# A change to a kernel

A Trainium2 kernel in raw Bass. Each change is traced through the code before it is run; then its result is given, and at the end why.

## The inputs

From the reference program:

~~~python
D_MODEL = 1024
BATCH = 1
SEQ = 256
DEPTH = 2
HEAD_DIM = 64
DIL_PAIRS = ((128, 1), (512, 4), (2048, 16))
N_DIL_GROUPS = len(DIL_PAIRS)
DIL_HEADS_PER_GROUP = 4
DIL_HEADS = N_DIL_GROUPS * DIL_HEADS_PER_GROUP
SB_HEADS = 4
DIL_WIDTH = DIL_HEADS * HEAD_DIM
SB_WIDTH = SB_HEADS * HEAD_DIM
DIL_OUT_WIDTH = DIL_HEADS_PER_GROUP * HEAD_DIM
N_BRANCHES = 2
IN_COLS = 3 * DIL_WIDTH + 3 * SB_WIDTH + N_BRANCHES * D_MODEL
D_FF = 2816
CONV_WIDTH = 3
ROPE_THETA = 500000.0
ROPE_DIM = HEAD_DIM // 4
Q_BLOCK = 128
NORM_EPS = 1e-5
MAX_POS_OFFSET = 4096
MASK_VALUE = -1e30
CHUNK = 64
N_MEM = 256
EPS = 1e-6
NEG_INF = -1e30
H_A = 8
DH_A = 64
D_LAT = 128
H_IDX = 8
DH_IDX = 64
TOPK_MAX = 256
H_B = 4
DH_B = 64
H_C = 16
H_C_KV = 2
G_C = H_C // H_C_KV
DH_C = 64
WINDOW = 128
WIN_CHUNKS = WINDOW // CHUNK
BAND = (WIN_CHUNKS + 1) * CHUNK
H_X = 4
DH_X = 64
D_FF_2 = 4 * D_MODEL
N_BUCKETS = 32
MAX_DIST = 1024
H_BIAS = H_A + H_B + H_C
N_EVEN = (DEPTH + 1) // 2
N_ODD = DEPTH // 2
def setup_inputs(seed=0):
    out = dict(first_inputs(seed))
    for name, value in second_inputs(seed + 1).items():
        if name != "x":
            out[name + "_2"] = value
    return out
def setup_inputs(seed=0):
    import zlib
    import numpy as np
    out = dict(_drawn_inputs(seed))
    spreads = {}
    factors = {'od_sinks_2': 8.0}
    for name, (base, spread) in spreads.items():
        noise = np.random.default_rng([zlib.crc32(name.encode()), seed]).standard_normal(out[name].shape)
        drawn = base * np.exp(spread * noise) if base else spread * noise
        out[name] = __import__('jax').numpy.asarray(drawn.astype(out[name].dtype))
    for name, factor in factors.items():
        out[name] = (out[name] * factor).astype(out[name].dtype)
    return out
~~~

## The kernel

This version passes the check below. Parts that the changes do not touch are left out, as marked.

~~~python
from contextlib import ExitStack
import concourse.bass as bass
import numpy as np
from concourse import mybir
F32 = mybir.dt.float32
F32R = mybir.dt.float32r
BF16 = mybir.dt.bfloat16
I32 = mybir.dt.int32
ALU = mybir.AluOpType
ACT = mybir.ActivationFunctionType
AX = mybir.AxisListType
P = 128
TT = 2
SEQ = TT * P
D = 1024
KD = D // P
DEPTH = 2
HD = 64
DIL = (1, 4, 16)
DIL_WINDOW = (128, 512, 2048)
NG, HG = 3, 4
QKV1 = 3072
GC = 256
NGC = 2 * D // GC
FF1 = 2816
FB = 256
NFB = FF1 // FB
FF2 = 4096
MB = 256
NMB = FF2 // MB
EV_COLS = 2760
OD_COLS = 1280
HA, HB, HC, HX = 8, 4, 16, 4
TOPK = 64
IN2_ORDER = ((1, 2, 0, 3, 4, 5), (0, 2, 1))
EVEN_GROUPS = {9: [("qi", 0), ("qi", 1)], 10: [("ki",), ("uk",)], 11: [("idx", 0, 0), ("idx", 0, 1)], 12: [("idx", 0, 2), ("idx", 0, 3)],
               13: [("ck",), ("qkb", 0)], 14: [("idx", 1, 0), ("qa", 0)], 15: [("idx", 1, 1), ("qa", 1)], 16: [("idx", 1, 2)],
               17: [("idx", 1, 3), ("qkb", 1)], 18: [("qkb", 2), ("ka", 0)], 19: [("ka", 1), ("va", 0)], 20: [("va", 1)], 99: [("qkb", 3)]}
ODD_GROUPS = {5: [("qk2", 0)], 6: [("qk2", 1)], 9: [("qk2", 4)], 99: [("qk2", 2), ("qk2", 3)]}
O2_GROUPS = (2, 3, 0, 1), (0, 1, 2, 3)
O2_CHUNKS = (KD // 2, 0), (0, KD // 2)
NBUCKET = 32
NBIAS = HA + HB + HC
ODD_NORMS = (23, 26)
# ... lines 45 to 52 stand in the diff
PB_AT = 1
WIDE_LAG, PAIR_LAG = 2, 2
BIG = 1e30
SENTINEL = -3e38
SCALE = HD ** -0.5
EPS1, EPS2 = 1e-5, 1e-6
LAM_INIT = 0.8 - 0.6
TWO_PI = 2.0 * np.pi
PI_HI, PI_MID = 6.28125, float(np.float32(TWO_PI - 6.28125))
PI_LO = float(np.float32(TWO_PI - 6.28125 - np.float64(np.float32(TWO_PI - 6.28125))))
ROUND = 12582912.0
CH = 2048
RAW = 3
HALF = CH // 2
HL = 4
C_ID, C_ONE, C_TRI, C_SBM, C_ADM, C_HOT, C_INV = 0, 128, 256, 384, 768, 1024, 1536
C_COLS = 1544
M_COLS = 3 * P + 3 * SEQ
BAND_SKEW = 16
BAND_LOADS = P // BAND_SKEW
BAND_W = 512
PITCH = 512
def shape_constants():
    c = np.zeros((P, C_COLS), np.float32)
    i = np.arange(P)
    c[:, C_ID:C_ID + P] = np.eye(P)
    c[:, C_ONE:C_ONE + P] = 1.0
    c[:, C_TRI:C_TRI + P] = i[:, None] >= i[None, :]
    q = np.arange(SEQ)
    c[:, C_SBM:C_SBM + SEQ] = BIG * (i[:, None] >= q[None, :])
    c[:, C_SBM + SEQ:C_SBM + SEQ + P] = BIG * (i[:, None] >= i[None, :])
    c[:64, C_ADM + 192:C_ADM + 256] = -BIG
    r = np.arange(383)
# ... lines 86 to 94 left out
    for qt in range(TT):
# ... lines 96 to 125 left out
def build_network(nc, a, out):
# ... lines 127 to 171 left out
    for l in range(DEPTH):
        even = l % 2 == 0
# ... lines 174 to 178 left out
        w, cols = (a["ev_w_in_2"][0], EV_COLS) if even else (a["od_w_in_2"][0], OD_COLS)
        for j in IN2_ORDER[l % 2]:
            plan.job(("in2", l, j), wide(w, 512 * j, min(512, cols - 512 * j)))
        for keys in (EVEN_GROUPS if even else ODD_GROUPS).values():
# ... lines 183 to 186 left out
        w = a["ev_w_out_2"][0] if even else a["od_w_out_2"][0]
# ... lines 188 to 229 left out
    with ExitStack() as ctx:
# ... lines 231 to 243 left out
        proj = sb("proj", [P, TT, QKV1])
# ... lines 245 to 247 left out
        o_nat = sb("o_nat", [P, TT, D])
# ... lines 249 to 261 left out
        ps = ctx.enter_context(nc.psum_tensor("ps", [P, 8, 512], F32))
# ... lines 263 to 287 left out
        gain_rows = o_nat[0:GAIN_ROWS - 2, 0, :]
# ... lines 289 to 319 left out
        pe_out = sem("pe_out")
# ... lines 321 to 323 left out
        ev_act = sem("ev_act")
# ... lines 325 to 391 left out
        sink_exp = sem("sink_exp")
        block = ctx.enter_context(nc.Block())
        def yb(tt, c):
            return 2 * tt + c % 2
        def in2_banks(l, p):
            late = (((4, (6, 2)), (5, (7, 3))), ((1, (1, 6)), (2, (7, 3))))[l % 2]
            return dict(late).get(p, (yb(0, p), yb(1, p)))
        def yxb(tt, c):
            return ((2, 3), (0, 1))[tt][c]
        def y2b(tt, c):
            return 6 * c + tt
        def unit(qt, slot, w, parts, bias, pv, o_bank, o_col, sel_mask=None):
            return dict(qt=qt, slot=slot, w=w, parts=parts, bias=bias, pv=pv, o_bank=o_bank, o_col=o_col, sel=sel_mask)
        def half(i):
            return 64 * (i % 2)
        def dilated_units():
            us = []
            for qt in range(TT):
                nk = P * (qt + 1)
                for h in range(HG):
                    parts, pv = [], []
                    for g in range(NG):
                        i = g * HG + h
                        b = half(i)
                        parts.append((g * nk, nk, qT[b:b + 64, i // 2, qt * P:qt * P + P], qT[b:b + 64, 6 + i // 2, 0:nk]))
                        pv += [proj[:, s, 1536 + i * HD:1536 + i * HD + HD] for s in range(qt + 1)]
                    at = (0, 3 * P)[qt]
                    us.append(unit(qt, h, 3 * nk, parts, dil_mask[:, at:at + 3 * nk], pv, 6, (qt * HG + h) * HD))
            return us
        def head_unit(qt, q, k, nk_of, bias, v, slot, o, masked):
            nk = nk_of(qt)
            return unit(qt, slot, nk, [(0, nk, q(qt), k(nk))], bias(qt, nk), [v(s) for s in range(nk // P)], *o(qt),
# ... lines 424 to 429 stand in the diff
            return lambda qt, nk: band[:, h, SEQ - nk:SEQ]
        def even_heads():
            hs = []
            for i in range(2 * HB):
# ... lines 434 to 440 stand in the diff
            for i in range(HA):
# ... lines 442 to 448 stand in the diff
            for i in range(HC):
                b, kv = half(i), i // 8
                hs.append((lambda qt, i=i, b=b: qT[b:b + 64, i // 2, qt * P:qt * P + P],
                           lambda nk, kv=kv, b=b: qT[b:b + 64, 8 + kv, 0:nk], causal, band_of(i),
                           lambda s, kv=kv: proj[:, s, 1152 + HD * kv:1152 + HD * kv + HD], i, out_at(HD * i), False))
            return hs
        def cross_heads():
            hs = []
            for i in range(HX):
                b = half(i)
                hs.append((lambda qt, i=i, b=b: qT[b:b + 64, i // 2, qt * P:qt * P + P],
                           lambda nk, i=i, b=b: qT[b:b + 64, 2 + i // 2, 0:nk], lambda qt: SEQ, lambda qt, nk: None,
                           lambda s, i=i: kvn[:, s, 256 + HD * i:256 + HD * i + HD], i, lambda qt, i=i: (6 + qt, HD * i), False))
            return hs
        stages = []
        for l in range(DEPTH):
            stages.append((("dil", l), dilated_units()))
        for l in range(DEPTH):
            if l % 2 == 0:
                heads = even_heads() + dsa_heads()
            else:
                heads = odd_heads()
            us = [head_unit(qt, *h) for j in range(0, len(heads), 2) for qt in range(TT) for h in heads[j:j + 2]]
            stages.append((("even" if l % 2 == 0 else "odd", l), us))
            stages.append((("cross", l), [head_unit(qt, *h) for qt in range(TT) for h in cross_heads()]))
        first_unit, n_units = {}, 0
        units_of = {}
        for k, us in stages:
            for d in us:
                d["wide"] = us[-1]["w"] > SEQ
                d["deep"] = k[0] == "cross"
                d["joint"] = k[0] == "even" and d["slot"] < 2 * HB
# ... lines 481 to 484 left out
        for k, us in stages:
            for i, d in enumerate(us):
                if d["wide"]:
                    eng = ("dve", "act")[i % 2]
                elif k[0] == "even":
# ... lines 490 to 494 left out
        n_joint = 2 * HB * TT // 2
# ... lines 496 to 499 left out
        for key in [k for l in range(DEPTH) for k in (("mix", l), ("ffn", l))] + [("final", 0)] + \
# ... lines 501 to 507 left out
        def wait_product(eng, key, tt, c=1):
            if c == 0 and key in by_columns:
                eng.wait_ge(cols_out, TT * by_columns.index(key) + tt + 1)
# ... lines 511 to 531 left out
        def evs_act2(l, what, j=0):
# ... lines 533 to 536 left out
            place = IN2_ORDER[l % 2].index(j) if what == "in2" else 0
# ... lines 538 to 558 left out
        def scores_of(u, d):
            if d["wide"]:
                return ps[:, 2 * (u % 2):2 * (u % 2) + 2, :].rearrange("p b n -> p (b n)")[:, 0:d["w"]]
            if d["deep"]:
                return ps[:, u % 4, 0:d["w"]]
            return ps[:, u % 2, 0:d["w"]]
        def scores_pair(u):
            return ps[:, u % 4:u % 4 + 2, 0:SEQ]
        def turned(u, d):
            if d["wide"]:
                return ps[:, 4:6, :].rearrange("p b n -> p (b n)")[:, 0:d["w"]]
            at = d["w"] * (u % 2)
            return ps[:, 4 + u // 2 % 2, at:at + d["w"]]
        def pair_width(d):
            return d["w"] if d["joint"] else 2 * d["w"]
        def turned_pair(u, d):
            return ps[:, 4 + u // 2 % 2, 0:pair_width(d)]
        def values_of(u, d, pair=False):
            if d["wide"]:
                at = 3072 + 768 * (u % 2)
                return work[:, at:at + d["w"]]
            at = 3072 + 512 * (u // 2 % 3)
            if pair:
                return work[:, at:at + pair_width(d)]
            at += d["w"] * (u % 2)
            return work[:, at:at + d["w"]]
        def bank_of(key):
            if key[0] == "qk2" and key[2] in (2, 3):
                return {2: 7, 3: 3}[key[2]]
            if key[0] == "qkx" and key[2] == 2:
                return 5
            if key[0] == "ox":
                return key[2]
# ... lines 592 to 598 stand in the diff
        def group_ready(eng, key):
            eng.wait_ge(pe_grp, plan.groups[key] + 1)
        @block.sync
        def _(sp):
            sp.dma_start(ident, a["cst"][:, C_ID:C_ID + P]).then_inc(ident_in, 16)
            x_src = a["x"][0].rearrange("(t p) d -> p t d", p=P)
            first = plan.chunks[0][2][0][2]
            kh, h = KD // 4, HALF
            sp.dma_start(x[:, :, 0:512], x_src[:, :, 0:512]).then_inc(x_in, 16)
            sp.dma_start(raw[:, 0, 0:h].rearrange("p (k n) -> p k n", k=kh), first[:, 0:kh, :]).then_inc(first_half_in, 16)
            sp.dma_start(x[:, :, 512:D], x_src[:, :, 512:D]).then_inc(x_rest_in, 16)
            sp.dma_start(raw[:, 0, h:CH].rearrange("p (k n) -> p k n", k=kh), first[:, kh:2 * kh, :]).then_inc(landed[0], 16)
            for n in range(1, NCH):
                kc, cols, srcs = plan.chunks[n]
                if n == RAW:
                    sp.dma_start(cst[:, P:], a["cst"][:, P:]).then_inc(cst_in, 16)
                    sp.dma_start(conv_rows[0:6, :], a["conv_w"].rearrange("l i d -> (l i) d")).then_inc(rows_in, 16)
                    sp.dma_start(conv_rows[6:8, :], a["conv_b"]).then_inc(rows_in, 16)
                    sp.dma_start(work[0:NBUCKET, 3840:3840 + NBIAS], a["rel_bias_table_2"]).then_inc(rows_in, 16)
                    sp.dma_start(gain_rows[0:2, :], a["norm_ffn"]).then_inc(rows_in, 16)
                    sp.dma_start(gain_rows[2:14, :], a["norm_g_2"].rearrange("l i d -> (l i) d")).then_inc(rows_in, 16)
                    sp.dma_start(gain_rows[14:16, :], a["xa_mem_norm_2"]).then_inc(rows_in, 16)
                    sp.dma_start(gain_rows[16:17, :], a["norm_final"].unsqueeze(0)).then_inc(rows_in, 16)
                    sp.dma_start(pos_i[:], a["positions"].rearrange("a (t p) -> p (a t)", p=P),
                                 allow_slow_non_contiguous=True).then_inc(pos_in, 16)
                if n >= RAW:
                    sp.wait_ge(hi_done, 2 * (n - RAW + 1))
                    sp.wait_ge(lo_done, 2 * (n - RAW + 1))
                dst = raw[:, n % RAW, 0:kc * cols].rearrange("p (k n) -> p k n", k=kc)
                for c0, w, src in srcs:
                    sp.dma_start(dst[:, :, c0:c0 + w], src).then_inc(landed[n % RAW], 16)
            out_dst = out[0].rearrange("(t p) d -> p t d", p=P)
            for c in range(2):
# ... lines 632 to 635 left out
        def _(pool):
# ... lines 637 to 658 left out
            for l in range(DEPTH):
# ... lines 660 to 670 left out
                if l == DEPTH - 1:
                    pool.wait_ge(pe_grp, plan.groups["mix", l, 3] + 1)
                    pool.dma_start(o_nat[:], a["mem_2"][0].rearrange("(t p) d -> p t d", p=P)).then_inc(mem_in, 16)
# ... lines 674 to 676 left out
                for b in range(NFB):
# ... lines 678 to 682 left out
                    if l == DEPTH - 1 and 1 <= b <= BAND_LOADS:
                        pool.wait_ge(ulo, g)
                        band_load(0, HA + HB, b - 1)
# ... lines 686 to 700 left out
            for l in range(DEPTH):
# ... lines 702 to 705 left out
                if l % 2 == 0:
                    root(("ckv", l), 2)
                    parts = [[o_nat[:, qt, c0:c0 + 512].rearrange("p (h d) -> p h d", d=P) for c0 in (512, 0)] for qt in range(TT)]
# ... lines 709 to 712 left out
                    total, r = small[:, 2:2 + TT, 0:HB], small[:, 4:4 + TT, 0:HB]
                    nc.gpsimd.tensor_tensor(r, total, small[:, 0, 0:TT * HB].rearrange("p (t h) -> p t h", t=TT), ALU.pow).then_inc(diff_step, 1)
                    pool.wait_ge(diff_step, l // 2 + 1)
                    for qt, (o, t) in enumerate(parts):
                        nc.gpsimd.tensor_tensor(o, o, r[:, qt].unsqueeze(2).to_broadcast([P, HB, P]), ALU.mult).then_inc(diff_ready, 1)
                for k, key in enumerate(("y2", "yx", "ym")):
                    if key == "ym" and l + 1 < DEPTH:
                        pool.dma_start(o_nat[:], a["mem_2"][0].rearrange("(t p) d -> p t d", p=P)).then_inc(mem_in, 16)
                        for i in range(BAND_LOADS):
                            pool.wait_ge(m_lo, NMB * l + i + 4)
                            band_load(HA + HB, HC, i)
# ... lines 724 to 735 left out
        def _(pe):
# ... lines 737 to 851 left out
            def spare(n, bank):
                for _ in range(n):
                    nc.tensor.matmul(ps[:, bank, :], ident_b[:], ident_b[:].unsqueeze(1).to_broadcast([P, 4, P]), start=True, stop=True)
            def stream(tag, l, src, ready, gs=(0, 1, 2, 3), spares=(0, 0, 0), ahead=2):
                turned, waited = [0], [0]
                def turn_to(i):
                    while turned[0] <= min(i, 3):
                        t = turned[0]
                        if t == 0 and spares[0]:
                            spare(spares[0], spares[2])
# ... lines 862 to 866 left out
                def need(i):
                    while waited[0] <= i:
                        turn_to(waited[0] + ahead - 1)
                        if waited[0] == 0 and spares[1]:
                            spare(spares[1], spares[2])
                        pe.wait_ge(grp_dve, plan.by_number[plan.groups[tag, l, gs[waited[0]]]][2])
                        waited[0] += 1
                return dict(turn_to=turn_to, need=need, place=gs.index, ahead=ahead)
# ... lines 875 to 957 left out
            def memory_stream(l):
                return stream("mem", l, o_nat, lambda h: pe.wait_ge(mem_in, 16 * (l + 1)))
# ... lines 960 to 962 left out
            spare(2, 0)
# ... lines 964 to 983 left out
            for l in range(DEPTH):
                def turn_qk(g):
                    c0 = 2 * P * g if g < 6 else 2304 + 2 * P * (g - 6)
                    turn_blocks(("qk1", l, g), [proj[:, tt, c0 + b * P:c0 + (b + 1) * P] for b in range(2) for tt in range(TT)])
# ... lines 988 to 1027 left out
                for h in range(HG):
                    pe.wait_ge(sb_att, HG * l + h + 1)
                    att = sba(h)
                    v = [proj[:, s, 2816 + h * HD:2816 + (h + 1) * HD] for s in range(TT)]
                    nc.tensor.matmul(ps[:, 6, h * HD:(h + 1) * HD], att[:, 0:P], v[0], start=True, stop=True)
                    at = (HG + h) * HD
                    nc.tensor.matmul(ps[:, 6, at:at + HD], att[:, P:SEQ], v[0], start=True, stop=False)
                    nc.tensor.matmul(ps[:, 6, at:at + HD], att[:, SEQ:384], v[1], start=False, stop=True).then_inc(sb_o, 1)
                def turn_branch(g):
                    c0 = 512 * ("a", "b").index(g)
                    turn_blocks(("y1", l, g), [o_nat[:, tt, c0 + b * P:c0 + (b + 1) * P] for b in range(2) for tt in range(TT)])
# ... lines 1039 to 1060 left out
                sm = stream("mix", l, o_nat, lambda h: pe.wait_ge(mixed, 4 * l + 2 * h + 2), ahead=1)
# ... lines 1062 to 1094 left out
            for l in range(DEPTH):
                even = l % 2 == 0
# ... lines 1097 to 1100 left out
                cols = EV_COLS if even else OD_COLS
                order = IN2_ORDER[l % 2]
                def blocks_of(c0):
                    return [proj[:, tt, c0 + b * P:c0 + (b + 1) * P] for b in range(2) for tt in range(TT)]
                def taken(*k):
                    pe.wait_ge(grp_act, plan.by_number[plan.groups[(k[0], l) + k[1:]]][1])
                def even_group(k):
# ... lines 1108 to 1114 left out
                    elif k[0] == "ck":
                        pe.wait_ge(c_ready, 2)
                        turn_blocks(key, [proj[:, tt, 512:640] for tt in range(TT)])
# ... lines 1118 to 1142 left out
                            mm = nc.tensor.matmul(bank[:, b * SEQ:(b + 1) * SEQ], ukT[:, 2 * k[1] + b, :], kicT[:, 1, :], start=True, stop=True)
                        mm.then_inc(pe_grp, 1)
                    else:
                        bank = group_bank(key)
                        nc.tensor.matmul(bank, kicT[:, 1, k[1] * P:k[1] * P + P], uv, start=True, stop=True).then_inc(pe_grp, 1)
                def odd_group(k):
                    g = k[1]
                    if g < 4:
                        pe.wait_ge(ev_act, evs_act2(l, "in2", g // 2))
                        turn_blocks(("qk2", l, g), blocks_of(2 * P * g))
                    else:
                        pe.wait_ge(kdup_ready, 2)
                        turn_blocks(("qk2", l, g), [kdup2(tt, kv) for kv in range(2) for tt in range(TT)])
                def groups_at(s):
                    for k in (EVEN_GROUPS if even else ODD_GROUPS).get(s, ()):
                        (even_group if even else odd_group)(k)
                def in2_half(p, h):
                    j = order[p]
                    banks = in2_banks(l, p)
                    c, half_of = divmod(h, 2)
                    n = min(512, cols - 512 * j)
                    half_chunk(plan.jobs["in2", l, j][c], half_of, mhi, mlo, c * (KD // 2), [[(0, n, banks[tt])] for tt in range(TT)],
                               c == 0, c == 1, sx if p == 0 else None)
                last = len(order) - 1
                for s in range(4 * last + (0 if even else 2)):
                    p, h = divmod(s, 4)
                    if h == 0 and p >= 2:
                        pe.wait_ge(ev_act, evs_act2(l, "in2", order[p - 2]))
                    groups_at(s)
                    in2_half(p, h)
                if even:
                    groups_at(4 * last)
# ... lines 1175 to 1187 stand in the diff
                        if i in EVEN_TURNS:
                            so["turn_to"](EVEN_TURNS.index(i))
                    so = stream("o2", l, o_nat, lambda h: pe.wait_ge(o_ready, o_counts["dsa", l]) if h else pe.wait_ge(diff_ready, TT * (l // 2 + 1)),
                                O2_GROUPS[0])
                    attention(("even", l), even_waits)
                else:
                    so = stream("o2", l, o_nat, lambda h: pe.wait_ge(o_ready, o_counts[("odd a", "odd b")[h], l]), O2_GROUPS[1])
                    pe.wait_ge(grp_dve, plan.by_number[plan.groups["qk2", l, 4]][2])
                    taken("qk2", 1)
                    def odd_waits(i):
                        if i in (0, 2):
                            in2_half(last, 2 + i // 2)
                        if i == 8:
                            groups_at(99)
                        if i + 1 == HC:
                            pe.wait_ge(grp_dve, plan.by_number[plan.groups["qk2", l, 2]][2])
                            taken("qk2", 3)
                        if i in ODD_TURNS:
                            so["turn_to"](ODD_TURNS.index(i))
                    attention(("odd", l), odd_waits)
                wide_job(("out2", l, 0), mhi, mlo, [y2b(0, 0), y2b(1, 0)], stream=so, ks=O2_CHUNKS[l % 2])
                wide_job(("out2", l, 1), mhi, mlo, [y2b(0, 1), y2b(1, 1)], ks=O2_CHUNKS[l % 2])
                sxx = stream("xx", l, x, x_half(x_count("y2", l)))
                memory_half(l, "k", 0, 2)
                sxx["turn_to"](1)
                memory_half(l, "k", 1, 2, middle=lambda: sxx["turn_to"](2))
                sxx["turn_to"](3)
                def query(tt, gs):
                    n = plan.jobs["wq", l][0]
                    for g in gs:
                        m = 2 * n + g // 2
                        if tt == 0:
# ... lines 1220 to 1236 left out
                def turn_query(tt):
                    pe.wait_ge((q0_ready, q1_ready)[tt], l + 1)
                    turn_blocks(("qkx", l, 1 + tt), [proj[:, tt, b * P:(b + 1) * P] for b in range(2)])
# ... lines 1240 to 1256 left out
                def turn_cross(tt):
                    pe.wait_ge(o_ready, o_counts["cross", l] - 1 + tt)
                    turn_blocks(("ox", l, tt), [o_nat[:, tt, b * P:(b + 1) * P] for b in range(2)])
                def first_up():
# ... lines 1261 to 1270 left out
                    spare(2, 7)
# ... lines 1272 to 1339 left out
        def _(act):
# ... lines 1341 to 1369 left out
            def stream_hi(tag, l, hi, row=None, gs=range(4), col=None):
                for g in gs:
# ... lines 1372 to 1374 left out
                    if col is not None:
                        nc.scalar.activation(hi[:, 2 * g:2 * g + 2, :], two(bank), ACT.Copy, scale=col).then_inc(grp_act, 1)
# ... lines 1377 to 1382 left out
            def take(key, dst, scale=1.0, cols=512, func=ACT.Copy):
                group_ready(act, key)
                bank = ps[:, bank_of(key), 0:cols]
                nc.scalar.activation(dst, bank, func, scale=scale).then_inc(grp_act, 1)
            def blocks(t, b0, n=2):
                return t[:, b0:b0 + n, :].rearrange("p b n -> p (b n)")
            def attention(key, each=None):
                us, u0 = units_of[key], first_unit[key]
                n, wide_units = len(us), us[-1]["wide"]
                slots = 2 if wide_units else 4
                def exponents(i):
                    u, d = u0 + i, us[i]
                    act.wait_ge(at_t, u + 1)
                    if u >= slots:
                        act.wait_ge(at_x, u - slots + 1)
                    s = d["slot"]
                    nc.scalar.activation(step_of(1536, u, d), step_of(0, u, d), ACT.Exp, scale=-1.0,
                                         bias=low[:, d["qt"], s:s + 1], accum_out=den[:, d["qt"], s:s + 1]).then_inc(at_e, 1)
                if wide_units:
                    for i in range(n + WIDE_LAG):
                        if each:
                            each(i)
                        if i < n:
                            exponents(i)
                        j = i - WIDE_LAG
                        if j >= 0 and copied_by[u0 + j][0] == "act":
                            act.wait_ge(at_x, u0 + j + 1)
                            if u0 + j >= 2:
                                act.wait_ge(at_o, u0 + j - 1)
                            nc.scalar.copy(values_of(u0 + j, us[j]), turned(u0 + j, us[j])).then_inc(at_ya, 1)
                    return
                for i in range(0, n + 2 * PAIR_LAG, 2):
# ... lines 1415 to 1428 stand in the diff
            def memory_hi(l, n0):
                split_half(n0 + 1)
                stream_hi("mem", l, ahi, row=gain_row["mem", l], gs=(0, 1))
                split_half(n0 + 3)
                stream_hi("mem", l, ahi, row=gain_row["mem", l], gs=(2, 3))
            def memory_product(l, which, bank):
                act.wait_ge(rstd_ready, rs_count["mem", l])
                product(("kv", l, which), 1)
                c0 = 256 * ("k", "v").index(which)
                for tt in range(TT):
                    nc.scalar.activation(kvn[:, tt, c0:c0 + 256], ps[:, bank, 256 * tt:256 * tt + 256], ACT.Copy,
                                         scale=rstd[:, NORM["mem", l], tt:tt + 1]).then_inc(ev_act, 1)
            act.dma_start(first_rows, a["norm_mix"]).then_inc(gains_in, 16)
            act.wait_ge(ident_in, 16)
            nc.scalar.copy(ident_b[:], ident).then_inc(ident_b_ready, 1)
            group_ready(act, "gains")
            nc.scalar.copy(gains[:, :, 0:2], ps[:, bank_of("gains"), 0:2 * KD].rearrange("p (k r) -> p k r", k=KD)).then_inc(grp_act, 1)
            act.wait_ge(grp_act, plan.by_number[plan.groups["gains"]][1])
            def take_conv():
                group_ready(act, "conv")
                bank = ps[:, bank_of("conv"), :]
                nc.scalar.copy(conv[:].rearrange("p k r -> p (k r)"), bank[:, 0:GAINS_AT])
                nc.scalar.copy(gains[:, :, 2:GAIN_ROWS], bank[:, GAINS_AT:GAINS_AT + KD * (GAIN_ROWS - 2)].rearrange("p (k r) -> p k r", k=KD)
                               ).then_inc(grp_act, 1)
                group_ready(act, "bias")
                nc.scalar.activation(band_rows, ps[0:NBIAS, 4 + plan.groups["bias"] % 2, :], ACT.Copy, scale=-1.0).then_inc(grp_act, 1)
            for l in range(DEPTH):
                m0 = 2 * plan.jobs["in1", l, 0][0]
                for g in range(4):
                    if l == 0 or g >= 2:
                        stream_hi("x1", l, ahi, row=gain_row["x1", l], gs=(g,))
                    split_half(m0 + (g if g < 2 else g + 2))
# ... lines 1461 to 1463 left out
                for j in range(QKV1 // 512):
                    split_half(2 * plan.jobs["in1", l, j][-1] + 4)
                    scaled(("in1", l, j), ("x1", l), lambda tt: proj[:, tt, 512 * j:512 * j + 512], 512, [yb(0, j), yb(1, j)])
# ... lines 1467 to 1549 left out
            for l in range(DEPTH):
                even = l % 2 == 0
# ... lines 1552 to 1561 left out
                cols = EV_COLS if even else OD_COLS
                order = IN2_ORDER[l % 2]
                def in2_out(j):
                    n = min(512, cols - 512 * j)
                    scaled(("in2", l, j), ("x2", l), lambda tt: proj[:, tt, 512 * j:512 * j + n], n, in2_banks(l, order.index(j)))
                def even_take(k):
# ... lines 1568 to 1577 left out
                        nc.scalar.activation(dst, src, ACT.Relu).then_inc(grp_act, 1)
                    elif k[0] == "qi":
                        take(key, blocks(qiT, 2 * k[1]))
                    elif k[0] == "ki":
                        take(key, kicT[:, 0, :], cols=SEQ)
                    elif k[0] == "ck":
                        take(key, kicT[:, 1, :], cols=SEQ)
                    elif k[0] == "qkb":
                        take(key, blocks(qT, 2 * k[1]), scale=-SCALE if k[1] < 2 else 1.0)
                    elif k[0] == "qa":
                        take(key, blocks(qT, 8 + 2 * k[1]), scale=-SCALE)
                    elif k[0] == "uk":
                        take(key, blocks(ukT, 0, 4))
                    elif k[0] == "ka":
                        take(key, blocks(qT, 12 + 2 * k[1]))
                    else:
                        take(key, proj[:, k[1], 0:512])
                def odd_take(k):
                    if k[1] % 2:
                        take(("qk2", l, k[1]), blocks(qT, 2 * k[1]), scale=-SCALE)
                n0 = 2 * plan.jobs["in2", l, order[0]][0]
                last = 4 * (len(order) - 1)
                def takes_at(s):
                    for k in (EVEN_GROUPS if even else ODD_GROUPS).get(s, ()):
                        (even_take if even else odd_take)(k)
                for s in range(last + (1 if even else 2)):
                    if s == 4 and l == 0:
                        split_half(n0 + 7)
                    if s % 4 == 0 and s:
                        in2_out(order[s // 4 - 1])
                    split_half(n0 + min(s + 3, last + 3))
                    takes_at(s)
                split_half(n0 + last + 3)
# ... lines 1611 to 1617 stand in the diff
                if even:
                    act.wait_ge(lam_arg, 2)
                    act.wait_ge(sub_ready, 1)
                    nc.scalar.activation(small[:, 7, 0:2], small[:, 6, 0:2], ACT.Exp).then_inc(lam_exp, 1)
                    n0 = 2 * plan.jobs["out2", l, 0][0]
                    def even_between(i):
                        last_product(i)
                        if i in EVEN_SPLITS:
                            split_half(n0 + EVEN_SPLITS[i])
                        if i == 34:
                            stream_hi("o2", l, mhi, gs=(2,), col=sub_col)
                    attention(("even", l), each=even_between)
                else:
                    def sink_share(part):
                        heads = slice(8 * part, 8 * part + 8)
                        for qt in range(TT):
                            act.wait_ge(sink_arg, 2 * part + qt + 1)
                            nc.scalar.activation(small[:, 12 + qt, heads], small[:, 14 + qt, heads], ACT.Exp).then_inc(sink_exp, 1)
                    n0 = 2 * plan.jobs["out2", l, 0][0]
                    def odd_between(i):
                        last_product(i)
                        if i == 18:
                            sink_share(0)
                        if i in ODD_SPLITS:
                            split_half(n0 + 2 + ODD_SPLITS.index(i))
                        if i == 34:
                            stream_hi("o2", l, mhi, gs=(0,))
                    split_half(n0 + 1)
                    attention(("odd", l), each=odd_between)
                    sink_share(1)
                g0, g1, g2, g3 = O2_GROUPS[l % 2]
                n0 = 2 * plan.jobs["out2", l, 0][0]
                split_half(n0)
                stream_hi("o2", l, mhi, gs=(g1,), col=sub_col if even else None)
# ... lines 1652 to 1669 left out
                nc.scalar.activation(proj[:, 0, 0:256], ps[:, 6, 0:256], ACT.Copy, scale=rstd[:, NORM["xx", l], 0:1]).then_inc(q0_ready, 1)
# ... lines 1671 to 1734 left out
        def _(dve):
# ... lines 1736 to 1763 left out
            def stream_lo(tag, l, hi, lo, row=None, gs=range(4), col=None):
                for g in gs:
# ... lines 1766 to 1769 left out
                    if col is not None:
                        nc.vector.scalar_tensor_tensor(out=lo[:, at, :], in0=two(bank), scalar=col, in1=hi[:, at, :].bitcast(F32),
# ... lines 1772 to 1850 left out
            def norm_out(key, first, n, dst, ended, sums=True, outputs=True):
                us, u0 = units_of[key], first_unit[key]
                d = us[first]
                qt, s, bank, col = d["qt"], d["slot"], d["o_bank"], d["o_col"]
# ... lines 1855 to 1861 left out
                if outputs:
                    nc.vector.tensor_tensor(dst, ps[:, bank, col:col + n * HD].rearrange("p (h d) -> p h d", d=HD),
                                            r.unsqueeze(2).to_broadcast([P, n, HD]), ALU.mult).then_inc(o_ready, 1)
            def heads_of(t, tt, c0, n, d=HD):
                return t[:, tt, c0:c0 + n * d].rearrange("p (h d) -> p h d", d=d)
# ... lines 1867 to 1871 left out
            def memory_squares(l):
                dve.wait_ge(mem_in, 16 * (l + 1))
                squares(("mem", l), lambda tt: o_nat[:, tt, :], D, junk=junk2)
# ... lines 1875 to 1898 left out
            for l in range(DEPTH):
# ... lines 1900 to 1927 left out
                for j in range(QKV1 // 512):
                    split_half(2 * plan.jobs["in1", l, j][-1] + 5)
                    if j == 2:
                        dve.wait_ge(ev_act, evs_act(l, 2))
                        dve.wait_ge(trig_done, 1)
                        qk = proj[:, :, 0:1536].rearrange("p t (h d) -> p t h d", d=HD)
# ... lines 1934 to 1964 left out
                for tt in range(TT):
                    nc.vector.tensor_copy(o_nat[:, tt, 512:768], ps[:, 6, SEQ * tt:SEQ * (tt + 1)]).then_inc(o_ready, 1)
# ... lines 1967 to 1979 left out
                for qt in range(TT):
                    norm_out(("dil", l), HG * qt, HG, heads_of(o_nat, qt, 0, HG), TT * HG)
# ... lines 1982 to 1985 left out
                def gate_a(c, n):
                    for tt in range(TT):
                        product(("pa", l), tt, c)
                        o = o_nat[:, tt, 512 * c:512 * c + 512]
                        n = mark(nc.vector.tensor_tensor(o, ps[:, 4 + 2 * c + tt, :], gates[:, tt, 512 * c:512 * c + 512], ALU.mult))
                    after(n)
                    for tt in range(TT):
                        o = o_nat[:, tt, 512 * c:512 * c + 512]
# ... lines 1994 to 2142 left out
            for l in range(DEPTH):
                even = l % 2 == 0
# ... lines 2145 to 2169 left out
                nc.vector.memset(band[0:64, 0:(HA + HB) if even else HC, 192:256], BIG)
                if not even:
                    nc.vector.memset(band[64:128, 0:HC, 0:64], BIG)
                def latent_sums():
                    dve.wait_ge(ev_act, evs_act2(l, "in2", 2))
                    kd = kdup[:, 0:256].rearrange("p (t i d) -> p t i d", t=TT, i=2)
                    nc.vector.tensor_copy(kd, proj[:, :, 1152:1216].unsqueeze(2).to_broadcast([P, TT, 2, HD])).then_inc(kdup_ready, 1)
                    squares(("ckv", l), lambda tt: proj[:, tt, 512:640], P)
                def latent_out():
                    dve.wait_ge(misc_in, 16 * 4)
                    dve.wait_ge(rstd_ready, rs_count["ckv", l])
                    for tt in range(TT):
                        c = proj[:, tt, 512:640]
# ... lines 2183 to 2193 left out
                def index_sum(qt, g):
# ... lines 2195 to 2198 left out
                    for i in range(2):
                        h = 4 * (g // 2) + g % 2 + 2 * i
                        ins = nc.vector.scalar_tensor_tensor(out=cand[qt][:, 0:nk], in0=relu_i[:, t % 2, i * SEQ:i * SEQ + nk],
                                                             scalar=proj[:, qt, 1216 + h:1217 + h], in1=adm if h == 0 else cand[qt][:, 0:nk],
# ... lines 2203 to 2217 left out
                def odd_keys():
                    dve.wait_ge(ev_act, evs_act2(l, "in2", 2))
                    kd = kdup.rearrange("p (t k i d) -> p t k i d", t=TT, k=2, i=2)
                    for tt in range(TT):
                        ins = nc.vector.tensor_copy(kd[:, tt], proj[:, tt, 1024:1152].rearrange("p (k d) -> p k d", d=HD).unsqueeze(2)
                                                    .to_broadcast([P, 2, 2, HD]))
# ... lines 2224 to 2235 left out
                        latent_out()
                    if s == 10:
                        lambda_sums()
                    if s in (11, 12):
                        index_sum(0, 2 * (s - 11))
                        index_sum(0, 2 * (s - 11) + 1)
                    if 13 <= s <= 15:
                        top_rounds(0, (0, 3, 6)[s - 13], (3, 6, 8)[s - 13])
                    if 15 <= s <= 18:
                        index_sum(1, s - 15)
                    if s >= 18:
                        top_rounds(1, (0, 3, 6)[s - 18], (3, 6, 8)[s - 18])
                def odd_step(s):
                    if s == 5:
                        qk2_take(0)
                    if s == 8:
                        odd_keys()
                    if s == 9:
                        qk2_take(4)
                last = 4 * (len(order) - 1)
                for s in range(last + (1 if even else 2)):
                    if even:
                        split_half(n0 + min(s + 3, last + 3))
                        even_step(s)
                    else:
                        odd_step(s)
                        split_half(n0 + min(s + 3, last + 3))
                split_half(n0 + last + 3)
                if even:
                    nlam = small[:, 7, 2:3]
                    n0 = 2 * plan.jobs["out2", l, 0][0]
                    def diff_out(qt):
# ... lines 2268 to 2274 stand in the diff
                            dve.wait_ge(lam_exp, 1)
                            link(nc.vector.tensor_tensor(nlam, small[:, 7, 1:2], small[:, 7, 0:1], ALU.subtract))
                            link(nc.vector.tensor_scalar(nlam, nlam, -LAM_INIT, None, ALU.add))
                        if i in EVEN_LOWS:
                            split_half(n0 + EVEN_LOWS[i])
                        if i in DIFF_OUTS:
                            diff_out(DIFF_OUTS.index(i))
                        if i in DIFF_SUMS:
                            qt = DIFF_SUMS.index(i)
                            dve.wait_ge(diff_sq, TT * (l // 2) + qt + 1)
                            total = small[:, 2 + qt, 0:HB]
                            link(nc.vector.tensor_reduce(total, heads_of(o_nat, qt, 0, HB, P), AX.X, ALU.add))
                            nc.vector.tensor_scalar(total, total, P * EPS2, None, ALU.add).then_inc(diff_sum, 1)
                        if i == 34:
                            stream_lo("o2", l, mhi, mlo, gs=(2,), col=sub_col)
                    attention(("even", l), each=even_between)
                else:
                    def odd_norm(qt, part, sums=True, outputs=True):
                        norm_out(("odd", l), 16 * part + 2 * qt, 8, heads_of(o_nat, qt, 512 * part, 8), 16 * (part + 1), sums, outputs)
                    def sink_args(part):
                        heads = slice(8 * part, 8 * part + 8)
                        dve.wait_ge(at_t, first_unit["odd", l] + 16 * (part + 1))
                        for qt in range(TT):
                            nc.vector.tensor_tensor(small[:, 14 + qt, heads], low[:, qt, heads], nsink[:, heads], ALU.subtract).then_inc(sink_arg, 1)
                    def odd_between(i):
                        if i == 10:
                            qk2_take(2)
                        if i == 16:
                            sink_args(0)
                        if i == 20:
                            dve.wait_ge(sink_exp, TT)
                            for qt in range(TT):
                                odd_norm(qt, 0, outputs=False)
                        if i in ODD_NORMS:
                            odd_norm(ODD_NORMS.index(i), 0, sums=False)
                        if i == 32:
                            sink_args(1)
                        if i in ODD_LOWS:
                            split_half(n0 + 1 + ODD_LOWS.index(i))
# ... lines 2314 to 2320 left out
                if even:
                    stream_lo("o2", l, mhi, mlo, gs=(g1,), col=sub_col)
                    for qt in range(TT):
                        norm_out(("even", l), 4 * HB + 2 * qt, HA, heads_of(o_nat, qt, 0, HA), 4 * HB + 2 * HA)
# ... lines 2325 to 2353 left out
                    nc.vector.tensor_reduce(low[:, d["qt"], d["slot"]:d["slot"] + 2], scores_pair(u), AX.X, ALU.min).then_inc(at_t, 2)
# ... lines 2355 to 2359 left out
                def query_out():
                    dve.wait_ge(rstd_ready, rs_count["xx", l])
                    wait_turned(dve, plan.jobs["wq", l][0])
                    nc.vector.tensor_scalar(proj[:, 1, 0:256], ps[:, 7, 0:256], rstd[:, NORM["xx", l], 1:2], None, ALU.mult).then_inc(q1_ready, 1)
# ... lines 2364 to 2406 left out
                norm_out(("cross", l), 0, HX, heads_of(o_nat, 0, 0, HX), HX)
                split_half(n0 + 14)
                cross_lo(0)
                norm_out(("cross", l), HX, HX, heads_of(o_nat, 1, 0, HX), TT * HX)
# ... lines 2411 to 2480 left out
~~~

## The check

Each version is built for the chip and then run in the instruction-level simulator with its race detector on. The run must end, and the outputs must be finite and agree with the reference within bounds. A version can fail by a data race, a semaphore race, a deadlock, NaN or inf, wrong values, a read of memory that it has not written, or a refusal by the build. The simulator fills memory that was never written with NaN and refuses most reads of bytes that still belong to an earlier tile.

## Change 1, to the kernel above

~~~diff
--- before.py
+++ after.py
@@ -45,8 +45,10 @@
 ODD_TURNS = (31, 33)
 ODD_SPLITS = (2, 8)
 ODD_LOWS = (1, 3, 9)
-EVEN_SPLITS = {2: 1, 4: 2, 6: 3}
-EVEN_LOWS = {3: 1, 5: 2, 7: 3}
+EVEN_FILL = (0, 2, 4, 6)
+EVEN_SPARES = range(8, 17, 2)
+EVEN_SPLITS = {2: 0, 26: 1, 30: 2}
+EVEN_LOWS = {3: 0, 27: 1, 31: 2}
 DIFF_OUTS = (21, 23)
 DIFF_SUMS = (23, 25)
 EVEN_TURNS = (33, 35)
@@ -424,6 +426,8 @@
                         sel[:, (0, P)[qt]:(0, P)[qt] + nk] if masked else None)
         def out_at(col):
             return lambda qt: ((6, 2)[qt] + col // 512, col % 512)
+        def out_beside(col):
+            return lambda qt: ((7, 3)[qt], col)
         def causal(qt):
             return P * (qt + 1)
         def band_of(h):
@@ -434,7 +438,7 @@
                 b = half(i)
                 hs.append((lambda qt, i=i, b=b: qT[b:b + 64, i // 2, qt * P:qt * P + P],
                            lambda nk, i=i, b=b: qT[b:b + 64, 4 + i // 2, 0:nk], causal, band_of(HA + i // 2),
-                           lambda s, i=i: proj[:, s, 2248 + P * (i // 2):2248 + P * (i // 2) + P], i, lambda qt, i=i: ((7, 3)[qt], P * (i // 2)), False))
+                           lambda s, i=i: proj[:, s, 2248 + P * (i // 2):2248 + P * (i // 2) + P], i, out_at(P * (i // 2)), False))
             return hs
         def dsa_heads():
             hs = []
@@ -442,7 +446,7 @@
                 b = half(i)
                 hs.append((lambda qt, i=i, b=b: qT[b:b + 64, 8 + i // 2, qt * P:qt * P + P],
                            lambda nk, i=i, b=b: qT[b:b + 64, 12 + i // 2, 0:nk], causal, band_of(i),
-                           lambda s, i=i: proj[:, s, HD * i:HD * i + HD], 2 * HB + i, out_at(HD * i), True))
+                           lambda s, i=i: proj[:, s, HD * i:HD * i + HD], 2 * HB + i, out_beside(HD * i), True))
             return hs
         def odd_heads():
             hs = []
@@ -592,7 +596,7 @@
             if key[0] == "o2" and key[1] % 2 and key[2] < 2:
                 return (6, 2)[key[2]]
             if key[0] == "o2" and key[1] % 2 == 0 and key[2] >= 2:
-                return (7, 3)[key[2] - 2]
+                return (6, 2)[key[2] - 2]
             if key[0] == "xm":
                 return (4, 5, 2, 3)[key[3]]
             return 4 + plan.groups[key] % 2
@@ -1175,13 +1179,15 @@
                     pe.wait_ge(ev_act, evs_act2(l, "in2", order[-3]))
                     taken("qkb", 2)
                     def even_waits(i):
-                        if i < 4:
-                            in2_half(last, i)
+                        if i in EVEN_FILL:
+                            in2_half(last, EVEN_FILL.index(i))
+                        if i in EVEN_SPARES:
+                            spare(1, 3)
                         if i == 0:
                             groups_at(99)
-                        if i == 1:
+                        if i == 7:
                             taken("qkb", 3)
-                        if i == 5:
+                        if i == 13:
                             pe.wait_ge(ev_act, evs_act2(l, "in2", order[-1]))
                         if i + 1 == 4 * HB:
                             pe.wait_ge(sel_ready, TT)
@@ -1415,14 +1421,14 @@
                     if each:
                         each(i)
                         each(i + 1)
-                    if i < n:
-                        exponents(i)
-                        exponents(i + 1)
                     j = i - 2 * PAIR_LAG
                     if j >= 0 and copied_by[u0 + j][0] == "act":
                         act.wait_ge(at_x, u0 + j + 2)
                         act.wait_ge(at_o, u0 + j - 4)
                         nc.scalar.copy(values_of(u0 + j, us[j], True), turned_pair(u0 + j, us[j])).then_inc(at_ya, 1)
+                    if i < n:
+                        exponents(i)
+                        exponents(i + 1)
             def spread_row(key, l):
                 act.wait_ge(row_out, row_at(key, l))
                 nc.scalar.copy(rstd_row, ps[:, 0, 0:SEQ]).then_inc(row_ready, 1)
@@ -1611,7 +1617,7 @@
                 def last_product(i):
                     if i == 1 and even:
                         takes_at(99)
-                    if i == 5:
+                    if i == (8 if even else 5):
                         in2_out(order[-1])
                     if i == 11 and not even:
                         takes_at(99)
@@ -2268,7 +2274,7 @@
                         dve.wait_ge(at_o, first_unit["even", l] + 4 * HB - 2 + 2 * qt)
                         r, total = (t[:, qt, 0:2 * HB].rearrange("p (h m) -> p h m", m=2)[:, :, 0] for t in (rden, den))
                         link(nc.vector.reciprocal(r, total))
-                        nc.vector.tensor_tensor(heads_of(o_nat, qt, 512, HB, P), ps[:, (7, 3)[qt], :].rearrange("p (h d) -> p h d", d=P),
+                        nc.vector.tensor_tensor(heads_of(o_nat, qt, 512, HB, P), ps[:, (6, 2)[qt], :].rearrange("p (h d) -> p h d", d=P),
                                                 r.unsqueeze(2).to_broadcast([P, HB, P]), ALU.mult).then_inc(diff_taken, 1)
                     def even_between(i):
                         if i == 0:
~~~

### Trace

1. The hunks, in order.
 - Constants: `EVEN_FILL = (0, 2, 4, 6)` and `EVEN_SPARES = range(8, 17, 2)` are new. `EVEN_SPLITS` and `EVEN_LOWS` get new places and start at half 0.
 - `out_beside` is new: banks (7, 3).
 - `even_heads` output moves from banks (7, 3) to `out_at`, banks (6, 2).
 - `dsa_heads` output moves from (6, 2) to (7, 3).
 - `bank_of` for the even `o2` groups 2 and 3 moves to (6, 2).
 - PE `even_waits`: halves of the last in2 job go to i = 0, 2, 4, 6; `spare(1, 3)` is added; the `qkb` 3 wait moves from 1 to 7; the `ev_act` wait moves from 5 to 13.
 - ACT pair loop: the value copy now comes before the exponents.
 - ACT `last_product`: in2_out moves from 5 to 8 for even layers.
 - DVE `diff_out` reads banks (6, 2).

2. Unit numbering. `even_heads() + dsa_heads()` gives 8 + 8 heads, walked in pairs with qt inside. Units 0 and 1 are heads 0 and 1 at qt 0, units 2 and 3 the same heads at qt 1, and units 8 to 11 are heads 4 and 5. Units 0 to 15 are differential and 16 to 31 are dsa, so n = 32. ACT walks i = 0, 2, ..., 34 and copies values of `j = i - 2 * PAIR_LAG`, or i - 4. The PE's own attention loop is left out.

3. Output columns. `out_at(P * (i // 2))` reaches at most 384 + 128 = 512, so `col // 512` is 0 and the banks are exactly 6 and 2. `out_beside(HD * i)` reaches 448 + 64 = 512. `diff_out` reads (6, 2), `norm_out` takes its bank from `d["o_bank"]`, and the transposes of `o2` groups 2 and 3 land in (6, 2) only behind `diff_ready`. Both sides of the swap use the same numbers.

4. Does the move to banks 6 and 2 meet an undrained projection? `in2_banks` with l even gives position 4 (j = 4) banks (6, 2) and position 5 (j = 5) banks (7, 3). ACT drains j = 4 at s = 20, through `in2_out(order[s // 4 - 1])`, before it enters attention. Unit 0's exponent follows on that same queue, and the Trainium skill calls ScalarE's queue strict FIFO. A value product needs that exponent's result, so it comes after the drain.

5. Is the value operand ready with the `ev_act` wait at 13? Heads 0 to 3 read `proj` columns 2248 to 2503, which belong to j = 4, covered by step 4. Heads 4 and 5 read 2504 to 2631, crossing into j = 5 at 2560; their first unit is 8. If the PE uses the lag that ACT shows, unit 8's value product is in pair 12, after the callbacks for 12 and 13. The wait at 13 fits that; the PE order itself is unseen.

6. `qkb` 3 writes `qT` blocks 6 and 7, keys of heads 4 and up, first needed by unit 8's scores. The wait at 7 precedes pair 8, and also a score issued one pair ahead after callback 7.

7. Now the spares. The function is `nc.tensor.matmul(ps[:, bank, :], ident_b[:], ..., start=True, stop=True)`: 128 partitions, 4 × 128 = 512 fp32 columns, all of bank 3. The callbacks fire at i = 8, 10, 12, 14 and 16. Who owns bank 3 then?
 - At i = 0, 2, 4, 6 the PE runs `in2_half(last, 0..3)`. In `half_chunk` the target is `[[(0, n, banks[tt])] ...]` with banks (7, 3): tt = 1 accumulates in bank 3, columns 0 to 199, since 2760 - 2560 = 200. The last of it is issued at i = 6.
 - The reader is ACT: `if i == (8 if even else 5): in2_out(order[-1])`, which scales banks 7 and 3 into `proj`, tt = 1 from bank 3.
 - The PE's wait for that reader is `if i == 13: pe.wait_ge(ev_act, evs_act2(l, "in2", order[-1]))`.
 So the spares at 8, 10 and 12 are issued after the product is written and before the wait that says it was read.

8. Could another chain close this? By PE callback 8 the PE must have been made to wait for ACT's callback 8. The waits printed in `even_waits` before it are `qkb` 3, taken by `takes_at(99)` at ACT i = 1, which is too early. The other link is `at_e`. ACT issues in2_out in callback 8, after exponents 6 and 7 and before exponents 8 and 9, so only a PE wait on exponent 8 or later covers it. With scores one pair ahead and transposes of the current pair, PE pair 6 waits for exponents 6 and 7 at most; with transposes lagging a pair, it waits for 4 and 5. In both layouts callback 8 comes before unit 8's transpose, so the first spare is uncovered. The body of the PE `attention` is left out, so this part is inferred, but the placements of the other waits agree with it.

9. The consequence. The spare at 8 has `start=True`, so it overwrites columns 0 to 199 of bank 3 with identity products while ACT may not have read them, or is reading them. The Trainium skill says that a TensorE write and a ScalarE read in one bank and quadrant at the same time is a `PSUM_COLLISION`, and that the hardware does not arbitrate. If the spare wins, `proj[128:256, 2560:2760]` gets identity values: the differential values of tt = 1 would be wrong too. The unordered pair comes first.

10. Spares at 14 and 16 lie after the wait at 13. The first dsa value product into bank 3 is of unit 18, pair 22 on the same lag, later than i = 16. Those two do no harm.

11. The ACT swap: copy j waits `at_x` for transposes of units j and j + 1, and `at_o` of u0 + j - 4, both for older units than exponents i and i + 1. No cycle shows. The delayed in2_out at ACT 8 waits for PE callback 6, which needs only earlier exponents; PE 13 then waits for ACT 8. No circular wait shows.

12. The splits: half 0 of out2 is prepared at ACT 2 and DVE 3. With `HL = 4` it would take the slot of the last in2 job's half 0, used by PE at i = 0. Halves 1 and 2 come at 26 to 31, after the in2 halves end at 6. `split_half`'s body is left out, but nothing printed conflicts.

13. Weighing. The bank swap, the later waits and the reordered copy close. The spare at i = 8 into bank 3 has no printed order against ACT's read of the last in2 product, and the `ev_act` wait that would give it stands at 13. Wrong values would follow only on some timings, after the race. The forecast is a data race on PSUM bank 3; the doubt is the unseen placement of the callback in the PE loop.

Verdict before the run: it fails with a data race (chance of passing: 17 in 100).

### Result

The version failed with a data race.

~~~text
PsumBankConflict: PSUM bank conflict (core 0): Activation READ(ps) and the earlier PE WRITE(ps) both use PSUM bank 3, partitions 0-31, and nothing orders them: the earlier instruction is PE instruction #4507 and engine Activation is only synchronized with PE instructions through #4501.
Prior Instruction I-6020 :  PE Matmult out=[dt.float32@ps_set+1536:[[4096, 128], [1, 512]]] in=[dt.bfloat16@ident_b_set:[[128, 128], [0, 4], [1, 128]], dt.bfloat16@ident_b_set:[[128, 128], [1, 128]]] start_tensor_calc=True stop_tensor_calc=True tile_size=(128, 128) tile_position=(0, 0) 
Current Instruction I-10953 : ACT Activation wait:S[pe_out]>=524 out=[dt.float32@proj_set+5632:[[6144, 128], [1, 200]]] in=[dt.float32@ps_set+1536:[[4096, 128], [1, 200]], 0, dt.float32@rstd_set+29:[[92, 128], [1, 1]], 0] func=ActivationFunctionType.Copy  update:S[ev_act]++1
~~~

## Trying a fix

Steps 7 to 9 found it: PE #4507, 512 columns of `ident_b`, is a `spare(1, 3)`. Activation's 200-column read of bank 3, waiting on `pe_out` 524, is `in2_out(order[-1])`. Spares must follow callback 13's `ev_act` wait, so only those at 14 and 16 stay.

~~~diff
--- before.py
+++ after.py
@@ -47,5 +47,5 @@
 ODD_LOWS = (1, 3, 9)
 EVEN_FILL = (0, 2, 4, 6)
-EVEN_SPARES = range(8, 17, 2)
+EVEN_SPARES = range(14, 17, 2)
 EVEN_SPLITS = {2: 0, 26: 1, 30: 2}
 EVEN_LOWS = {3: 0, 27: 1, 31: 2}
~~~

The spares at 14 and 16 come after the PE has waited for the last in2 product to be read, and likely before unit 18 writes bank 3. Dropping three matmuls adds no wait, so no new deadlock. What may still show is a fault the race hid: the swapped output banks, the later splits of out2, or the ACT reordering, whose helpers are partly left out. Passing is likelier than not. Chance of passing: 76 in 100.

The patched version passed the check.

The run confirms that with the spares at 8, 10 and 12 gone the race is gone; the patched version was not run on a chip. The patch cures the fault and gives up three of the five fillers. "Spares must follow callback 13's `ev_act` wait" is too strong: that wait moved ahead of the first spare would order the pair as well. Whether it would be free of deadlock rests on the left-out PE `attention`. "512 columns of `ident_b`" describes the output; `ident_b` has 128, read four times.

## Why change 1 failed

The message says that a PE write and an Activation read use one bank and quadrant and nothing orders them; the rule for the chip is on the PSUM page of the Trainium skill: TensorE writing and ScalarE reading one bank and quadrant at once raises `PSUM_COLLISION`, without arbitration. Before the change no filler ran in these callbacks, and the PE's wait for the last in2 product stood at i = 5, ahead of the value products that needed it. The chip could be harmed too, by that error or by identity products read into `proj`; not run.

The trace in hindsight. The forecast was right. Step 7 decided it. Step 8's argument that no other chain covers the first spare rested on the left-out PE `attention`; the result settles that doubt. Its words "only a PE wait on exponent 8 or later covers it" are too narrow: where `copied_by` gives ACT the copy of units 4 and 5, that copy also follows callback 8 and raises `at_ya`, so a PE wait on it would serve too; the run shows that no such wait came before the spare that raced.

Step 9 is false in "`proj[128:256, 2560:2760]` gets identity values": `proj` has 128 partitions, so the place is `proj[:, 1, 2560:2760]`, as the message's offset 5632 = 3072 + 2560 shows.

Steps 5 and 10 took the PE's lag from ACT's, and step 12 left `split_half` unseen. The patched version keeps the bank swap, the reordered copies and the splits, and the check found no fault in them together; no run tested any of them alone.

To carry over. When filler matmuls are added to a PSUM bank, find the last reader of what that bank holds and check that some PE wait that covers that read, directly or through a later step of the reader's engine, is issued before the first filler, above all when the same change moves the reader or the wait later. Check too that the last filler is issued before the next product that the bank must hold.
